# A change to a kernel

A Trainium2 kernel in Tile. Each change is traced through the code before it is run; then its result is given, and at the end why.

## The inputs

From the reference program:

~~~python
D_MODEL = 1024
BATCH = 1
SEQ = 2048
DEPTH = 2
N_EVEN = (DEPTH + 1) // 2
N_ODD = DEPTH // 2
NSA_HEADS = 8
NSA_KV_HEADS = 2
NSA_GROUP = NSA_HEADS // NSA_KV_HEADS
NSA_HEAD_DIM = 64
NSA_WIDTH = NSA_HEADS * NSA_HEAD_DIM
NSA_KV_WIDTH = NSA_KV_HEADS * NSA_HEAD_DIM
CMP_BLOCK = 32
CMP_STRIDE = 16
SLC_BLOCK = 64
SLC_TOPK = 8
WINDOW = 512
Q_BLOCK = 128
FORCE_BONUS = 1e4
NEG_INF = -1e30
SGU_GROUPS = 8
SGU_GROUP_DIM = 64
SGU_WIDTH = SGU_GROUPS * SGU_GROUP_DIM
SGU_CHUNK = 128
CONV_WIDTH = D_MODEL
CONV_KERNEL = 31
RMS_EPS = 1e-6
LN_EPS = 1e-5
EVEN_SPLIT_SIZES = (NSA_WIDTH, NSA_KV_WIDTH, NSA_KV_WIDTH, NSA_KV_WIDTH, NSA_KV_WIDTH,
                    NSA_KV_WIDTH, NSA_KV_WIDTH, 3 * NSA_HEADS, NSA_WIDTH,
                    SGU_WIDTH, SGU_WIDTH, SGU_WIDTH)
EVEN_IN_WIDTH = sum(EVEN_SPLIT_SIZES)
EVEN_MIX_WIDTH = NSA_WIDTH + SGU_WIDTH
kernel_name = "nsa_sgu_conformer_hybrid"
_first_inputs = setup_inputs
_narrow_inputs = setup_inputs
~~~

The reference program's inputs, by name, type and shape:

~~~text
x: float32 [1, 2048, 1024]
norm_pre: float32 [2, 1024]
norm_post: float32 [2, 1024]
even_w_in: float32 [1, 1024, 3352]
even_cmp_k_pe: float32 [1, 32, 64]
even_cmp_k_w1: float32 [1, 2048, 64]
even_cmp_k_w2: float32 [1, 64, 64]
even_cmp_v_pe: float32 [1, 32, 64]
even_cmp_v_w1: float32 [1, 2048, 64]
even_cmp_v_w2: float32 [1, 64, 64]
even_sgu_ln_g: float32 [1, 512]
even_sgu_ln_b: float32 [1, 512]
even_sgu_w: float32 [1, 8, 128, 128]
even_sgu_b: float32 [1, 8, 128]
even_w_out: float32 [1, 1024, 1024]
odd_w_in: float32 [1, 1024, 3072]
odd_dw_w: float32 [1, 31, 1024]
odd_dw_b: float32 [1, 1024]
odd_ln_g: float32 [1, 1024]
odd_ln_b: float32 [1, 1024]
odd_w_out: float32 [1, 1024, 1024]
~~~

## The kernel

This version passes the check below. Parts that the changes do not touch are left out, as marked.

~~~python
from contextlib import ExitStack
import concourse.bass as bass
import concourse.tile as tile
from concourse import mybir
from concourse.masks import make_identity
from concourse._compat import with_exitstack
F32 = mybir.dt.float32
F32R = mybir.dt.float32r
I32 = mybir.dt.int32
BF16 = mybir.dt.bfloat16
AF = mybir.ActivationFunctionType
ALU = mybir.AluOpType
AX = mybir.AxisListType
PSUM = bass.MemoryType.PSUM
DRAM = bass.MemoryType.DRAM
P = 128
S = 2048
D = 1024
KT = D // P
NT = S // P
HALF = 1024
NEG = -1e30
LOWEST = -3e38
PICKED = 1e30
TAPS = 31
RMS_EPS = 1e-6
LN_EPS = 1e-5
C_Q, C_KC, C_VC, C_KS, C_VS, C_KW, C_VW, C_G, C_ZA, C_U, C_V, C_ZB = (
    0, 512, 640, 768, 896, 1024, 1152, 1280, 1304, 1816, 2328, 2840)
def merge(a, na, b, nb):
    ia = ib = 0
    while a is not None or b is not None:
        if b is None or (a is not None and ia * nb <= ib * na):
            if next(a, merge) is merge:
                a = None
            ia += 1
        else:
            if next(b, merge) is merge:
                b = None
            ib += 1
class Trunk:
    def __init__(self, ctx, tc, args):
        self.tc, self.nc, self.a, self.ctx = tc, tc.nc, args, ctx
        self.n = 0
        self.turns = 0
    def name(self, s):
        self.n += 1
        return f"{s}_{self.n}"
    def pool(self, ctx, name, bufs=1, space=None):
        kw = {} if space is None else {"space": space}
        return ctx.enter_context(self.tc.tile_pool(name=name, bufs=bufs, **kw))
    def tile(self, pool, shape, dt, tag, bufs=None):
        kw = {} if bufs is None else {"bufs": bufs}
        return pool.tile(shape, dt, name=self.name(tag), tag=tag, **kw)
    def split(self, hi, lo, src, hi_eng, lo_eng):
        if hi_eng is self.nc.scalar:
            self.nc.scalar.copy(hi, src)
        else:
            hi_eng.tensor_copy(hi, src)
        lo_eng.tensor_tensor(lo, src, hi.bitcast(F32), ALU.subtract)
    def rstd(self, pool, out, mean_sq, eps):
        v = self.nc.vector
        shape = list(out.shape)
        x = self.tile(pool, shape, F32, "rs_x", 2)
        i = self.tile(pool, shape, I32, "rs_i", 2)
        t = self.tile(pool, shape, F32, "rs_t", 2)
        v.tensor_scalar(x, mean_sq, eps, None, ALU.add)
        v.tensor_scalar(i, x.bitcast(I32), 1, None, ALU.logical_shift_right)
        v.tensor_scalar(out.bitcast(I32), i, -1, 0x5F3759DF, ALU.mult, ALU.add)
        v.tensor_scalar(x, x, -0.5, None, ALU.mult)
        for _ in range(3):
            v.tensor_tensor(t, out, out, ALU.mult)
            v.tensor_tensor(t, t, x, ALU.mult)
            v.scalar_tensor_tensor(out, t, 1.5, out, ALU.add, ALU.mult)
    def load_w(self, pool, pieces):
        nc = self.nc
        n = sum(p.shape[1] for p in pieces)
        raw = self.tile(pool, [P, KT, n], F32, "wraw", 1)
# ... lines 79 to 83 left out
        hi = self.tile(pool, [P, KT, n], F32R, "whi")
        lo = self.tile(pool, [P, KT, n], F32R, "wlo")
        self.split(hi, lo, raw, nc.scalar, nc.gpsimd)
        return hi, lo
    def dense_T(self, w, c0, hs):
# ... lines 89 to 91 left out
        for hhi, hlo in hs:
            o = self.tile(self.ps, [P, 512], F32, "A")
            for k in range(KT):
                wk = slice(c0, c0 + P)
                nc.tensor.matmul(o, whi[:, k, wk], hhi[:, k], start=(k == 0), stop=False)
                nc.tensor.matmul(o, whi[:, k, wk], hlo[:, k], start=False, stop=False)
                nc.tensor.matmul(o, wlo[:, k, wk], hhi[:, k], start=False, stop=(k == KT - 1))
            outs.append(o)
        return outs
    def dense_N(self, out, h, t0, w, c0, n):
        nc = self.nc
        whi, wlo = w
        hhi, hlo = h
        for k in range(KT):
            nc.tensor.matmul(out, hhi[:, k, t0:t0 + P], whi[:, k, c0:c0 + n],
                             start=(k == 0), stop=False)
            nc.tensor.matmul(out, hhi[:, k, t0:t0 + P], wlo[:, k, c0:c0 + n],
                             start=False, stop=False)
            nc.tensor.matmul(out, hlo[:, k, t0:t0 + P], whi[:, k, c0:c0 + n],
                             start=False, stop=(k == KT - 1))
    def load_rows(self, pool, rows, tags=None, tag="xin", bufs=4):
        xs = []
        for j, r in enumerate(rows):
            if tags is None:
                x = self.tile(pool, [P, D], F32, tag, bufs)
            else:
                if j % 2 == 0:
                    pair = self.tile(pool, [P, 2, D], F32, tags[j // 2])
                x = pair[:, j % 2]
            self.nc.sync.dma_start(x, r)
            xs.append(x)
        return xs
    def normed_T(self, pool, xs, g, bufs, tags=("hhi", "hlo")):
        nc = self.nc
        hhi = self.tile(pool, [P, KT, 512], F32R, tags[0], bufs)
        hlo = self.tile(pool, [P, KT, 512], F32R, tags[1], bufs)
        ss = self.tile(pool, [P, 4], F32, "nss", 2)
        rs = self.tile(pool, [P, 4], F32, "nrs", 2)
        for j, x in enumerate(xs):
            junk = self.tile(pool, [P, D], BF16, "junk")
            nc.scalar.activation(junk, x, AF.Square, scale=1.0 / 32, accum_out=ss[:, j:j + 1])
        self.rstd(pool, rs, ss, RMS_EPS)
        for j, x in enumerate(xs):
            nc.vector.tensor_scalar(x, x, rs[:, j:j + 1], None, ALU.mult)
        for k in range(KT):
            pt = self.tile(self.ps, [P, 512], F32, "T", 2)
            for j in range(4):
                nc.tensor.transpose(pt[:, P * j:P * j + P], xs[j][:, P * k:P * k + P], self.ident)
            nc.scalar.activation(hhi[:, k], pt, AF.Copy, scale=g[:, k:k + 1])
            nc.vector.scalar_tensor_tensor(hlo[:, k], pt, g[:, k:k + 1], hhi[:, k].bitcast(F32),
                                           ALU.mult, ALU.subtract)
        return hhi, hlo
    def setup(self):
        nc, a = self.nc, self.a
        c = self.c = self.pool(self.ctx, "const")
        dr = self.dr = self.pool(self.ctx, "spill", 1, DRAM)
        self.q_d = dr.tile([2, 512, S], F32, name="q_d", tag="q_d")
        self.ksw_d = dr.tile([2, 256, S], F32, name="ksw_d", tag="ksw_d")
        self.vsw_d = dr.tile([S, 4, P], F32, name="vsw_d", tag="vsw_d")
        self.kvc_d = dr.tile([256, S], F32, name="kvc_d", tag="kvc_d")
        self.za_d = dr.tile([512, S], F32, name="za_d", tag="za_d")
        self.ab_d = dr.tile([D, S], F32, name="ab_d", tag="ab_d")
        self.x1_d = dr.tile([S, D], F32, name="x1_d", tag="x1_d")
        self.y_d = dr.tile([D, 8, 256], F32, name="y_d", tag="y_d")
        self.yc_d = dr.tile([D, 8, 256], F32, name="yc_d", tag="yc_d")
        self.z_d = dr.tile([D, 8, 256], F32, name="z_d", tag="z_d")
        self.dwr_d = dr.tile([D, 47], F32, name="dwr_d", tag="dwr_d")
        self.same = c.tile([P, 16], F32, name="same", tag="same")
        self.ident = c.tile([P, P], F32, name="ident", tag="ident")
        make_identity(nc, self.ident)
        nc.vector.tensor_reduce(self.same, self.ident.rearrange("q (j c) -> q c j", c=16), AX.X, ALU.add)
        self.gpre = c.tile([P, 2, KT], F32, name="gpre", tag="gpre")
    def load_gpre(self):
        for l in range(2):
            self.nc.sync.dma_start(self.gpre[:, l], self.a["norm_pre"][l].rearrange("(k p) -> p k", p=P))
    def setup_sgu(self, pool):
        nc, a = self.nc, self.a
        wn = self.tile(pool, [P, D], F32, "xin", 4).rearrange("p (g j) -> p g j", g=8)
# ... lines 170 to 172 left out
        self.sw_hi = pool.tile([P, 8, P], F32R, name="sw_hi", tag="sw_hi")
        self.sw_lo = pool.tile([P, 8, P], F32R, name="sw_lo", tag="sw_lo")
        for q in range(2):
            pt = self.tile(self.ps, [P, 512], F32, "T", 2)
# ... lines 177 to 180 left out
        self.sb = pool.tile([P, 8], F32, name="sb", tag="sb")
        nc.sync.dma_start(self.sb, a["even_sgu_b"][0].rearrange("g i -> i g"))
        self.sg = pool.tile([P, 2, 512], F32, name="sg", tag="sg")
# ... lines 184 to 186 left out
    def project(self, half):
        nc, a = self.nc, self.a
        W = a["even_w_in"][0]
# ... lines 190 to 192 left out
        rows = lambda s: [a["x"][0, r:r + P, :] for r in range(s, s + 512, P)]
# ... lines 194 to 201 left out
        def plain_T(w, c0, dst):
            for c, o in enumerate(self.dense_T(w, c0, hs)):
                st = self.tile(hp, [P, 512], F32, "stage", 4)
                nc.scalar.copy(st, o)
                nc.sync.dma_start(dst[:, t0 + 512 * c:t0 + 512 * c + 512], st)
        def split_T(w, c0, dst, f, scale):
            for c, o in enumerate(self.dense_T(w, c0, hs)):
                hi = self.tile(hp, [P, 512], F32R, "sthi", 2)
                lo = self.tile(hp, [P, 512], F32R, "stlo", 2)
                s = slice(t0 + 512 * c, t0 + 512 * c + 512)
                nc.scalar.mul(hi, o, scale)
                nc.vector.scalar_tensor_tensor(lo, o, scale, hi.bitcast(F32), ALU.mult, ALU.subtract)
                nc.sync.dma_start(dst[0, f:f + P, s], hi.bitcast(F32))
                nc.sync.dma_start(dst[1, f:f + P, s], lo.bitcast(F32))
        gvs = [self.tile(hp, [P, 4, 512], F32, "gv", 2) for _ in range(2)]
        wv.append(self.load_w(self.wp, [col(C_V + 256, 256)]))
        for i, w in enumerate(wv):
            for t in range(8):
                o = self.tile(self.ps, [P, 512], F32, "A")
# ... lines 221 to 227 left out
        for c in range(2):
            vhi = self.tile(hp, [P, 4, 512], F32R, "vhi")
            vlo = self.tile(hp, [P, 4, 512], F32R, "vlo")
            mv = self.tile(hp, [P, 4, 2], F32, "bmv", 2)
            rs = self.tile(hp, [P, 4], F32, "brs", 2)
            for t in range(4):
                st = self.tile(hp, [P, 6], F32, "bst", 2)
# ... lines 235 to 248 left out
            for g in range(8):
                o = self.tile(self.ps, [P, 512], F32, "A")
# ... lines 251 to 257 left out
        for t in range(8):
            o = self.tile(self.ps, [P, 512], F32, "A")
            self.dense_N(o[:, :280], hs[t // 4], P * (t % 4), w, 0, 280)
            kt = half * 8 + t
            st = self.tile(hp, [P, 4, P], F32R, "vstage", 2)
# ... lines 263 to 274 left out
        for i in range(4):
# ... lines 276 to 279 left out
            for c, o in enumerate(self.dense_T(wu, P * (i % 2), hs)):
                st = self.tile(hp, [P, 512], F32, "stage", 4)
                nc.scalar.activation(st, o, AF.Gelu_apprx_tanh)
                gu.append(st)
            for c, o in enumerate(self.dense_T(wz, P * (i % 2), hs)):
                st = gu[c]
                th = self.tile(hp, [P, 512], F32, "th", 2)
# ... lines 287 to 289 left out
                pt = self.tile(self.ps, [P, 512], F32, "T", 2)
# ... lines 291 to 296 left out
        for i in range(2):
            w = self.load_w(self.wp, [col(C_ZA + 256 * i, 256)])
            for j in range(2):
                f = 256 * i + P * j
                for c, o in enumerate(self.dense_T(w, P * j, hs)):
                    st = self.tile(hp, [P, 512], F32, "stage", 4)
                    th = self.tile(hp, [P, 512], F32, "th", 2)
# ... lines 304 to 307 left out
    def compress(self, pool):
# ... lines 309 to 312 left out
        w1s = self.tile(pool, [P, 2, 8, P], F32, "vlo")
        nc.gpsimd.memset(w1s, 0.0)
        for ty, nm in enumerate(("k", "v")):
            w2 = self.tile(pool, [P, P], F32, "w2")
            nc.gpsimd.memset(w2, 0.0)
            pe = self.tile(pool, [P, 32], F32, "pe")
# ... lines 319 to 322 left out
            o = self.tile(self.ps, [P, 512], F32, "A")
            src = self.tile(pool, [P, S], F32, "vhi")
            nc.sync.dma_start(src, self.kvc_d[P * ty:P * ty + P, :])
            w1d = a[f"even_cmp_{nm}_w1"][0].rearrange("(l d) e -> d l e", d=64)
            for l in range(32):
# ... lines 328 to 332 left out
                blk = self.tile(pool, [P, P], F32, "blk", 3)
                nc.vector.tensor_scalar(blk[:, :nb], src[:, l:l + 16 * nb - 15:16], pe[:, l:l + 1], None, ALU.add)
                nc.tensor.matmul(o[:, :nb], w1[:, l % 8], blk[:, :nb], start=(l == 0), stop=(l == 31))
            hs = self.tile(pool, [P, P], F32, "hs")
            th = self.tile(pool, [P, P], F32, "cth")
# ... lines 338 to 340 left out
            o2 = self.tile(self.ps, [P, 512], F32, "A")
# ... lines 342 to 354 left out
    def attention_consts(self, c):
        nc = self.nc
        self.winm = c.tile([P, 640], F32, name="winm", tag="winm")
# ... lines 358 to 362 left out
        self.cmpm = c.tile([P, 248], F32, name="cmpm", tag="cmpm")
# ... lines 364 to 367 left out
        self.rowok = c.tile([P, 1], F32, name="rowok", tag="rowok")
# ... lines 369 to 371 left out
        self.bonus = c.tile([P, NT, 32], F32, name="bonus", tag="bonus")
# ... lines 373 to 381 left out
    def load_q(self, qt):
        nc, ap = self.nc, self.ap_
        hi = self.tile(ap, [P, 8, P], F32R, "qhi", 3)
        lo = self.tile(ap, [P, 4, P], F32R, "qlo", 3)
        src = self.q_d[:, :, P * qt:P * qt + P].rearrange("y (h d) t -> y d h t", d=64)
        for g in range(2):
            r = slice(64 * g, 64 * g + 64)
            nc.sync.dma_start(hi[r].bitcast(F32), src[0])
            nc.sync.dma_start(lo[r].bitcast(F32), src[1, :, 4 * g:4 * g + 4])
        return hi, lo
    def load_kv(self, c):
        nc = self.nc
        s = slice(512 * c, 512 * c + 512)
        src = self.ksw_d[:, :, s].rearrange("x (y g d) t -> x g d y t", g=2, d=64)
        for g in range(2):
            r, q = slice(64 * g, 64 * g + 64), slice(64 - 64 * g, 128 - 64 * g)
            nc.sync.dma_start(self.K[r, :, g, s].bitcast(F32), src[0, g])
            nc.sync.dma_start(self.K[q, :, g, s].bitcast(F32), src[1, g])
        nc.sync.dma_start(self.V[:, 4 * c:4 * c + 4].bitcast(F32),
                          self.vsw_d[s].rearrange("(k p) y d -> p k y d", p=P))
    def scores(self, out, q, g, r, K, ks):
        nc = self.nc
        hi, lo = q
        rows = slice(64 * g, 64 * g + 64)
        nc.tensor.matmul(out, hi[:, 4 * g + r, :], K[:, g, ks], start=True, stop=False)
        nc.tensor.matmul(out, lo[rows, r, :], K[rows, g, ks], start=False, stop=True)
    def ttr(self, out, in0, mask, acc):
        self.nc.vector.tensor_tensor_reduce(out=out, in0=in0, in1=mask, scale=1.0, scalar=LOWEST,
                                            op0=ALU.add, op1=ALU.max, accum_out=acc)
    def stage_c(self, qt, g, q):
        nc, ap = self.nc, self.ap_
        Pc = self.tile(ap, [P, 4, P], F32, "Pc", 4)
        mx = self.tile(ap, [P, 4], F32, "cmx", 2)
        sm = self.tile(ap, [P, 4], F32, "csm", 2)
        o = self.tile(self.ps, [P, 4, P], F32, "A", 3)
# ... lines 417 to 429 left out
        if qt >= 4:
            pad = self.tile(ap, [P, 132], F32, "pad", 2)
            tmp = self.tile(ap, [P, P], F32, "ctmp", 2)
            imp = self.tile(ap, [P, 32], F32, "imp", 2)
            half = self.tile(ap, [P, 33], F32, "half", 2)
            top = self.tile(ap, [P, 8], F32, "top", 2)
            bm = self.tile(ap, [P, 32], F32, "bm", 4)
# ... lines 437 to 456 left out
    def stage_s(self, qt, g, pair, q, bm, out):
        nc, ap = self.nc, self.ap_
        mx = self.tile(ap, [P, 2, 2, 5], F32, "smx", 3)
        sm = self.tile(ap, [P, 2, 2], F32, "ssm", 3)
        nm = self.tile(ap, [P, 2, 2], F32, "nm", 3)
# ... lines 462 to 465 left out
        Ps = [self.tile(ap, [P, S], F32, "Ps", 4) for _ in range(2)]
        Pw = [self.tile(ap, [P, 640], F32, "Pw", 4) for _ in range(2)]
        out.append((Ps, Pw))
        for r in range(2):
# ... lines 470 to 472 left out
            for i, s in enumerate(range(w0, end, step)):
                o = self.tile(self.ps, [P, 512], F32, "A", 3)
# ... lines 475 to 480 left out
            for s in range(0, end, 512):
                e = min(s + 512, end)
                o = self.tile(self.ps, [P, 512], F32, "A", 3)
# ... lines 484 to 510 left out
    def stage_v(self, qt, g, pair, Pc, Ps, Pw):
        nc, ap = self.nc, self.ap_
        w0 = max(0, qt - 4)
        items = [([Pc[:, 2 * pair + r] for r in range(2)], self.Vc[:, g])]
        for k in range(w0, qt + 1):
            items.append(([Pw[r][:, P * (k - w0):P * (k - w0) + P] for r in range(2)], self.V[:, k, 2 + g]))
        for k in range(qt + 1):
            items.append(([Ps[r][:, P * k:P * k + P] for r in range(2)], self.V[:, k, g]))
        O = self.tile(self.ps, [P, 256], F32, "O", 1)
        def turn(i):
            two = items[i:i + 2]
            n = 256 * len(two)
            pt = self.tile(self.ps, [P, 512], F32, "T", 4)
            for j, (ps, _) in enumerate(two):
                for r in range(2):
                    c = 256 * j + P * r
                    nc.tensor.transpose(pt[:, c:c + P], ps[r], self.ident)
            hi = self.tile(ap, [P, 512], F32R, "pth", 5)
            lo = self.tile(ap, [P, 512], F32R, "ptl", 5)
            self.turns += 1
            if self.turns % 5:
                self.split(hi[:, :n], lo[:, :n], pt[:, :n], nc.scalar, nc.vector)
            else:
                raw = self.tile(ap, [P, 512], F32, "ptr", 2)
                nc.scalar.copy(raw[:, :n], pt[:, :n])
                nc.scalar.copy(hi[:, :n], pt[:, :n])
                nc.gpsimd.tensor_tensor(lo[:, :n], raw[:, :n], hi[:, :n].bitcast(F32), ALU.subtract)
            return hi, lo
        LAG = 6
        ready = {}
        for i in range(0, len(items) + LAG, 2):
            if i < len(items):
                ready[i] = turn(i)
            i -= LAG
            if i >= 0:
                hi, lo = ready.pop(i)
                for j, (_, v) in enumerate(items[i:i + 2]):
                    c = slice(256 * j, 256 * j + 256)
                    nc.tensor.matmul(O, v, hi[:, c], start=(i + j == 0), stop=False)
                    nc.tensor.matmul(O, v, lo[:, c], start=False, stop=(i + j == len(items) - 1))
            yield
        f = 256 * g + P * pair
        hd = lambda t: t.rearrange("(h d) t -> d h t", d=64)
        t = self.tile(ap, [64, 256], F32, "osum", 2)
        nc.scalar.copy(t, O[64:128, :])
        nc.vector.tensor_tensor(t, O[0:64, :], t, ALU.add)
        nc.sync.dma_start(hd(self.ab_d[f:f + P, P * qt:P * qt + P]), t.rearrange("d (h t) -> d h t", t=P))
        yield
    def attention(self):
        order = [*range(NT)]
        units = [(qt, g, p) for qt in order for g in range(2) for p in range(2)]
        q, c, loaded = {}, {}, [0]
        def front(i):
            if i >= len(units):
                return
            qt, g, p = units[i]
            if p == 0:
                if g == 0:
                    while loaded[0] <= qt // 4:
                        self.load_kv(loaded[0])
                        loaded[0] += 1
                    q[qt] = self.load_q(qt)
                c[qt, g] = self.stage_c(qt, g, q[qt])
        front(0)
        front(2)
        prev = None
        for i, (qt, g, p) in enumerate(units):
            if p == 0:
                front(i + 4)
            out = []
            n_s = 2 * (1 + (2 if qt >= 4 else 1) + (qt + 4) // 4)
            s = self.stage_s(qt, g, p, q[qt], c[qt, g][1], out)
            if prev is None:
                for _ in s:
                    pass
            else:
                pq = prev[0]
                n_v = (1 + pq + 1 + min(pq, 4) + 1 + 1) // 2 + 3
                merge(s, n_s, self.stage_v(*prev), n_v)
            prev = (qt, g, p, c[qt, g][0], *out[0])
        for _ in self.stage_v(*prev):
            pass
    def wout_pieces(self, W, raws, places):
        nc = self.nc
        w = {}
        for i in range(4):
            n, h = divmod(i, 2)
            raw = self.tile(*raws[i][:1], [P, 4, 512], F32, raws[i][1])
            nc.sync.dma_start(raw, W[512 * h:512 * h + 512, 512 * n:512 * n + 512]
                              .rearrange("(k p) n -> p k n", p=P))
            w[n, h] = [self.tile(pool, [P, 4, 512], F32R, tag) for pool, tag in places[i]]
            self.split(*w[n, h], raw, nc.scalar, nc.gpsimd)
        return w
    def out_project(self, lhs, w, gpost, scale, resid, write):
        nc, pool = self.nc, self.lp
        x = self.tile(pool, [P, D], F32, "x", 5)
        nc.sync.dma_start(x, resid)
        ss = self.tile(pool, [P, 2], F32, "oss", 2)
        rs = self.tile(pool, [P, 1], F32, "ors", 2)
        junk = self.tile(pool, [P, D], BF16, "junk")
        t = self.tile(pool, [P, D], F32, "yn")
        hhi, hlo = lhs
        ys = []
        for n in range(2):
            y = self.tile(self.ps, [P, 512], F32, "A")
            for k in range(KT):
                wh, wl = (part[:, k % 4] for part in w[n, k // 4])
                nc.tensor.matmul(y, hhi[:, k], wh, start=(k == 0), stop=False)
                nc.tensor.matmul(y, hhi[:, k], wl, start=False, stop=False)
                nc.tensor.matmul(y, hlo[:, k], wh, start=False, stop=(k == KT - 1))
            nc.scalar.activation(junk[:, 512 * n:512 * n + 512], y, AF.Square, scale=scale / 32,
                                 accum_out=ss[:, n:n + 1])
            ys.append(y)
        nc.vector.tensor_tensor(ss[:, 0:1], ss[:, 0:1], ss[:, 1:2], ALU.add)
        self.rstd(pool, rs, ss[:, 0:1], RMS_EPS)
        for n, y in enumerate(ys):
            c = slice(512 * n, 512 * n + 512)
            nc.vector.scalar_tensor_tensor(t[:, c], y, rs, gpost[:, c], ALU.mult, ALU.mult)
        nc.gpsimd.tensor_tensor(x, x, t, ALU.add)
        nc.sync.dma_start(write, x)
        return x
    def load_gpost(self, l, scale):
        g = self.tile(self.lp, [P, D], F32, "gpost")
        self.nc.sync.dma_start(g, self.a["norm_post"][l:l + 1, :].to_broadcast([P, D]))
        if scale != 1.0:
            self.nc.vector.tensor_scalar(g, g, scale, None, ALU.mult)
        return g
    def chunk_tags(self, c):
        return f"h{2 * c}", f"h{2 * c + 1}"
    def out1(self, inner):
        nc, a, lp = self.nc, self.a, self.lp
        w = self.wout_pieces(a["even_w_out"][0], [(lp, f"h{i}") for i in range(4)],
                             [[(inner, f"w{i}h"), (inner, f"w{i}l")] for i in range(4)])
        gpost = self.load_gpost(0, 1.0)
        hs, xs = [], []
        for i in range(NT):
            s = P * i
            raw = self.tile(lp, [P, 12, P], F32, ("wraw", "whiA", "wloA")[(i + 2) % 3])
            nc.sync.dma_start(raw[:, 0:8], self.ab_d[:, s:s + P].rearrange("(k p) t -> p k t", p=P))
            nc.sync.dma_start(raw[:, 8:12], self.za_d[:, s:s + P].rearrange("(k p) t -> p k t", p=P))
            nc.vector.tensor_tensor(raw[:, 0:4], raw[:, 0:4], raw[:, 8:12], ALU.mult)
            lhs = [self.tile(lp, [P, KT, P], F32R, "b4", 5) for _ in range(2)]
            self.split(*lhs, raw[:, 0:8], nc.scalar, nc.vector)
            if i in (4, 8):
                tags = self.chunk_tags(len(hs))
                norm = xs
                xs = []
            else:
                norm = None
            xs.append(self.out_project(lhs, w, gpost, 1.0, a["x"][0, s:s + P, :], self.x1_d[s:s + P, :]))
            if norm:
                hs.append(self.normed_T(lp, norm, self.gpre[:, 1], 1, tags))
        return hs
    def layer1_in(self, inner, half, hs, conv=None):
        nc, a, pool = self.nc, self.a, self.lp
        W = a["odd_w_in"][0]
        m0 = half * P
        by_phase = lambda t, c: t[:, :, 64 * c:64 * c + 64].rearrange("q p m -> q m p")
        flat = lambda t: t.rearrange("q (m p) -> q m p", p=8)
        self.piece = getattr(self, "piece", 0)
        def load(pieces):
            i, self.piece = self.piece, self.piece + 1
            raw = self.tile(pool, [P, KT, 256], F32, "wraw")
            o = 0
            for p in pieces:
                w = p.shape[1]
                nc.sync.dma_start(raw[:, :, o:o + w], p.rearrange("(k p) n -> p k n", p=P))
                o += w
            where, tag = ((pool, "A"), (inner, "B"))[i % 2]
            hi = self.tile(where, [P, KT, 256], F32R, "whi" + tag)
            lo = self.tile(where, [P, KT, 256], F32R, "wlo" + tag)
            self.split(hi, lo, raw, nc.scalar, nc.gpsimd)
            return hi, lo
        def gated(k):
            w = load([W[:, i * D + P * k:i * D + P * k + P] for i in range(2)])
            yt = self.tile(pool, [P, 8, P], F32, "b4", 5)
            th = self.tile(pool, [P, 2, 512], F32, "b4", 5)
            for c, o in enumerate(self.dense_T(w, P, hs)):
                nc.scalar.activation(th[:, c], o, AF.Tanh, scale=0.5)
            for c, o in enumerate(self.dense_T(w, 0, hs)):
                nc.vector.scalar_tensor_tensor(by_phase(yt, c), flat(th[:, c]), 1.0, flat(o),
                                               ALU.add, ALU.mult)
            nc.sync.dma_start(self.y_d[P * k:P * k + P, :, m0:m0 + P], yt)
        def zgate(k):
            w = load([W[:, 2 * D + P * k:2 * D + P * k + 256]])
            st = [self.tile(pool, [P, 8, P], F32, "b4", 5) for _ in range(2)]
            for c in range(2):
                th = self.tile(pool, [P, 2, 512], F32, "b4", 5)
                for j in range(2):
                    o, = self.dense_T(w, P * j, hs[c:c + 1])
                    nc.scalar.activation(th[:, j], o, AF.Tanh, scale=0.5)
                    nc.vector.scalar_tensor_tensor(by_phase(st[j], c), flat(th[:, j]), 1.0, flat(o),
                                                   ALU.add, ALU.mult)
            for j in range(2):
                nc.sync.dma_start(self.z_d[P * (k + j):P * (k + j) + P, :, m0:m0 + P], st[j])
        for k in range(KT):
            gated(k)
            if conv and k:
                conv(k - 1)
        zgate(0)
        if conv:
            conv(KT - 1)
        yield
        for k in range(2, KT, 2):
            zgate(k)
            yield
    def load_hs(self):
        return [self.normed_T(self.lp, self.load_rows(self.lp, [self.x1_d[r:r + P, :] for r in range(s, s + 512, P)],
                                                      tag="x", bufs=5),
                              self.gpre[:, 1], 1, self.chunk_tags(c))
                for c, s in enumerate((HALF, HALF + 512))]
    def conv_setup(self, c):
        nc, a = self.nc, self.a
        nq = 47
        dwn = self.tile(c, [P, D], F32, "xin", 4)[:TAPS]
        nc.sync.dma_start(dwn, a["odd_dw_w"][0])
        rev = self.tile(c, [TAPS, nq], F32, "rev")
# ... lines 728 to 730 left out
        dwr = self.tile(c, [P, KT, nq], F32, "dwr")
        for k in range(KT):
            o = self.tile(self.ps, [P, 512], F32, "A")
# ... lines 734 to 736 left out
    def conv_bias(self, pool, tmp):
        nc = self.nc
        b = self.tile(tmp, [P, KT], F32, "cb_in")
        nc.sync.dma_start(b, self.a["odd_dw_b"][0].rearrange("(k p) -> p k", p=P))
        out = self.tile(pool, [P, 8, KT], F32, "cb")
        o = self.tile(self.ps, [P, 512], F32, "A")
        for g in range(8):
            sel = self.tile(tmp, [P, 8, 16], F32, "cb_sel", 2)
            nc.vector.tensor_copy(sel, self.ident[:, None, 16 * g:16 * g + 16].to_broadcast([P, 8, 16]))
            nc.tensor.matmul(o[:, 8 * g:8 * g + 8], sel.rearrange("q p c -> q (p c)"), b, start=True, stop=True)
        nc.scalar.copy(out.rearrange("q g k -> q (g k)"), o[:, :64])
        self.cb = out
    def conv(self, pool, k):
        nc = self.nc
        nq = 47
        wt = self.tile(pool, [P, 8, 40], F32, "wt")
        for p in range(8):
            nc.sync.dma_start(wt[16 * p:16 * p + 16], self.dwr_d[P * k:P * k + P, 7 - p:nq - p]
                              .rearrange("(g c) q -> c g q", c=16))
        wh = self.tile(pool, [P, 8, 40], F32R, "wh", 2)
        wl = self.tile(pool, [P, 8, 40], F32R, "wl", 2)
        self.split(wh, wl, wt, nc.vector, nc.vector)
        cols = lambda t, g: t[:, g].bitcast(F32)[:, :, None].to_broadcast([P, 40, 16])
        chan = self.same[:, None, :].to_broadcast([P, 40, 16])
        shape = lambda t: t.rearrange("q j (x c) -> q (j x) c", c=16)
        by_row = lambda d, p: d[P * k:P * k + P, p, :].rearrange("(g c) m -> c g m", c=16)
        raw = self.tile(pool, [P, 8, 260], F32, "yraw")
        nc.gpsimd.memset(raw[:, :, 0:4], 0.0)
        for p in range(8):
            nc.sync.dma_start(raw[16 * p:16 * p + 16, :, 4:], by_row(self.y_d, p))
        hi = self.tile(pool, [P, 8, 260], F32R, "yhi")
        lo = self.tile(pool, [P, 8, 260], F32R, "ylo")
        for g2 in range(0, 8, 2):
            s2 = slice(g2, g2 + 2)
            self.split(hi[:, s2], lo[:, s2], raw[:, s2], nc.scalar, nc.vector)
            o = self.tile(self.ps, [P, 2, 256], F32, "A")
            for i in range(2):
                g = g2 + i
                ch = self.tile(pool, [P, 5, P], F32R, "ch", 2)
                cl = self.tile(pool, [P, 5, P], F32R, "cl", 2)
                nc.vector.tensor_tensor(shape(ch), cols(wh, g), chan, ALU.mult)
                nc.vector.tensor_tensor(shape(cl), cols(wl, g), chan, ALU.mult)
                n = 0
                for j in range(5):
                    s = slice(4 - j, 260 - j)
                    for w, y in ((ch, hi), (ch, lo), (cl, hi)):
                        nc.tensor.matmul(o[:, i], w[:, j], y[:, g, s], start=(n == 0), stop=(n == 14))
                        n += 1
                nc.scalar.activation(raw[:, g, 4:], o[:, i], AF.Identity, bias=self.cb[:, g, k:k + 1])
        for p in range(8):
            nc.sync.dma_start(by_row(self.yc_d, p), raw[16 * p:16 * p + 16, :, 4:])
    def layer1_consts(self):
        nc, a, pool = self.nc, self.a, self.lp
        cv = self.tile(pool, [P, 2, KT], F32, "cv")
        for i, nm in enumerate(("odd_ln_g", "odd_ln_b")):
            nc.sync.dma_start(cv[:, i], a[nm][0].rearrange("(k p) -> p k", p=P))
        self.hcv = self.tile(pool, [P, 2, KT], F32, "hcv")
        nc.vector.tensor_scalar(self.hcv, cv, 0.5, None, ALU.mult)
        self.mean1 = self.tile(pool, [P, P], F32, "mean1")
        nc.gpsimd.memset(self.mean1, 1.0 / D)
    def chunk2(self, d, c, q):
        h, p = c // 4, 2 * (c % 4)
        return d[512 * q:512 * q + 512, p:p + 2, P * h:P * h + P].rearrange("(k c) p m -> c k p m", c=P)
    def gated_norm(self, c):
        nc, pool = self.nc, self.lp
        v = nc.vector
        b4 = lambda: self.tile(pool, [P, 4, 256], F32, "b4", 5)
        wide = lambda t: t[:, None, :].to_broadcast([P, 4, 256])
        Y = [self.tile(pool, [P, 4, 256], F32, "x", 5) for _ in range(2)]
        for q in range(2):
            for i in range(4):
                h, p = c // 4, 2 * (c % 4)
                r = P * (4 * q + i)
                nc.sync.dma_start(Y[q][:, i].rearrange("c (p m) -> c p m", p=2),
                                  self.yc_d[r:r + P, p:p + 2, P * h:P * h + P])
        def mean(s):
            v.tensor_tensor(s[:, 0:2], s[:, 0:2], s[:, 2:4], ALU.add)
            v.tensor_tensor(s[:, 0], s[:, 0], s[:, 1], ALU.add)
            o = self.tile(self.ps, [P, 512], F32, "T", 2)
            nc.tensor.matmul(o[:, :256], self.mean1, s[:, 0], start=True, stop=True)
            return o[:, :256]
        s = b4()
        v.tensor_tensor(s, Y[0], Y[1], ALU.add)
        m = mean(s)
        sq = []
        for y in Y:
            v.tensor_tensor(y, y, wide(m), ALU.subtract)
            sq.append(b4())
            nc.scalar.activation(sq[-1], y, AF.Square)
        nc.gpsimd.tensor_tensor(sq[0], sq[0], sq[1], ALU.add)
        var = mean(sq[0])
        rs = self.tile(self.w2, [P, 256], F32, "lrs", 2)
        v.tensor_scalar(rs, var, LN_EPS, None, ALU.add)
        v.reciprocal(rs, rs)
        nc.scalar.sqrt(rs, rs)
        for q, y in enumerate(Y):
            z = b4()
            for i in range(4):
                h, p = c // 4, 2 * (c % 4)
                r = P * (4 * q + i)
                nc.sync.dma_start(z[:, i].rearrange("c (p m) -> c p m", p=2),
                                  self.z_d[r:r + P, p:p + 2, P * h:P * h + P])
            v.tensor_tensor(y, y, wide(rs), ALU.mult)
            for i in range(4):
                k = 4 * q + i
                nc.gpsimd.tensor_scalar(y[:, i], y[:, i], self.hcv[:, 0, k:k + 1], self.hcv[:, 1, k:k + 1],
                                        ALU.mult, ALU.add)
            t = b4()
            nc.scalar.activation(t, y, AF.Tanh)
            v.scalar_tensor_tensor(y, t, 1.0, y, ALU.add, ALU.mult)
            v.tensor_tensor(y, y, z, ALU.mult)
        return Y
    def gated_split(self, c, Y):
        nc = self.nc
        hi, lo = (self.tile(self.lp, [P, KT, 256], F32R, t) for t in self.chunk_tags(c % 2))
        for q, y in enumerate(Y):
            s = slice(4 * q, 4 * q + 4)
            self.split(hi[:, s], lo[:, s], y, nc.scalar, nc.vector)
        return hi, lo
    def out2(self, c, lhs, w, gpost):
        rows = lambda d: d.rearrange("(m p) d -> p m d", p=8)
        for i in range(2):
            h, p = c // 4, 2 * (c % 4) + i
            tok = lambda d: rows(d)[p, P * h:P * h + P, :]
            ts = slice(P * i, P * i + P)
            self.out_project([t[:, :, ts] for t in lhs], w, gpost, 0.5, tok(self.x1_d), tok(self.a["out"][0]))
    def tail(self):
        with ExitStack() as ctx:
            self.ps = self.pool(ctx, "ps2", 6, PSUM)
            lp = self.lp = self.pool(ctx, "late")
            with ExitStack() as c1:
                hs = self.out1(self.pool(c1, "o1"))
            inner = self.pool(ctx, "l1")
            self.layer1_consts()
            with ExitStack() as c2:
                self.conv_bias(lp, self.pool(c2, "cbs"))
            for _ in self.layer1_in(inner, 0, hs):
                pass
            c2 = ctx.enter_context(ExitStack())
            cp = self.pool(c2, "conv")
            z = self.layer1_in(inner, 1, self.load_hs(), lambda k: self.conv(cp, k))
            next(z)
            c2.close()
            wp = self.w2 = self.pool(ctx, "w2")
            next(z)
            Y = [self.gated_norm(0)]
            next(z)
            places = [[(wp, f"w{i}h"), (wp, f"w{i}l")] for i in range(3)] + [[(lp, "whiA"), (lp, "wloA")]]
            w = self.wout_pieces(self.a["odd_w_out"][0], [(lp, "wraw")] * 4, places)
            gpost = self.load_gpost(1, 0.5)
            Y.append(self.gated_norm(1))
            next(z)
            n = 8
            lhs = self.gated_split(0, Y[0])
            for c in range(n):
                if c + 1 < n:
                    nxt = self.gated_split(c + 1, Y[c + 1])
                if c + 2 < n:
                    Y.append(self.gated_norm(c + 2))
                self.out2(c, lhs, w, gpost)
                lhs = nxt
    def run(self):
        self.setup()
        mid = self.ctx.enter_context(ExitStack())
        c = self.pool(mid, "mid")
        self.Kc = c.tile([P, 2, P], F32R, name="Kc", tag="Kc")
        self.Vc = c.tile([P, 2, P], F32R, name="Vc", tag="Vc")
        self.gates = c.tile([P, NT, 24], F32, name="gates", tag="gates")
        with ExitStack() as ctx:
            self.ps = self.pool(ctx, "ps1", 4, PSUM)
            self.hp = self.pool(ctx, "hp")
            self.wp = self.pool(ctx, "wp", 2)
            for half in range(2):
                self.project(half)
            self.conv_setup(self.hp)
        with ExitStack() as ctx:
            kv = self.pool(ctx, "kv")
            self.K = kv.tile([P, 2, 2, S], F32R, name="K", tag="K")
            self.V = kv.tile([P, NT, 4, P], F32R, name="V", tag="V")
            with ExitStack() as c1:
                self.ps = self.pool(c1, "psa", 4, PSUM)
                self.ap_ = self.pool(c1, "attn")
                self.attention_consts(self.ap_)
                self.attention()
        mid.close()
        self.tail()
_INS = ["x", "norm_pre", "norm_post", "even_w_in", "even_cmp_k_pe", "even_cmp_k_w1", "even_cmp_k_w2",
        "even_cmp_v_pe", "even_cmp_v_w1", "even_cmp_v_w2", "even_sgu_ln_g", "even_sgu_ln_b",
        "even_sgu_w", "even_sgu_b", "even_w_out", "odd_w_in", "odd_dw_w", "odd_dw_b", "odd_ln_g",
        "odd_ln_b", "odd_w_out"]
@with_exitstack
def trunk_kernel(ctx: ExitStack, tc: tile.TileContext, args):
    Trunk(ctx, tc, args).run()
def kernel(**inputs):
# ... lines 931 to 935 left out
    for name in _INS:
        v = np.ascontiguousarray(inputs[name])
        arrays[f"in_{name}_dram"] = v
        args[name] = nc.dram_tensor(f"in_{name}_dram", v.shape, mybir.dt.from_np(v.dtype),
                                    kind="ExternalInput").ap()
    args["out"] = nc.dram_tensor("out_0_dram", (1, S, D), F32, kind="ExternalOutput").ap()
# ... lines 942 to 946 left out
~~~

## The check

Each version is built for the chip and then run in the instruction-level simulator with its race detector on. The run must end, and the outputs must be finite and agree with the reference within bounds. A version can fail by a data race, a semaphore race, a deadlock, NaN or inf, wrong values, a read of memory that it has not written, or a refusal by the build. The simulator fills memory that was never written with NaN and refuses most reads of bytes that still belong to an earlier tile. Tile gives a tile its slot at its first write; tiles of one tag take their slots in the order in which the code first writes them, while other ready work may be reordered; a deadlock over slots is found when the kernel is built.

## Change 1, to the kernel above

~~~diff
--- before.py
+++ after.py
@@ -27,6 +27,12 @@
 LN_EPS = 1e-5
 C_Q, C_KC, C_VC, C_KS, C_VS, C_KW, C_VW, C_G, C_ZA, C_U, C_V, C_ZB = (
     0, 512, 640, 768, 896, 1024, 1152, 1280, 1304, 1816, 2328, 2840)
+class Halves:
+    def __init__(self, parts):
+        self.parts = parts
+    def __getitem__(self, i):
+        p, k, *rest = i
+        return self.parts[k // 4][(p, k % 4, *rest)]
 def merge(a, na, b, nb):
     ia = ib = 0
     while a is not None or b is not None:
@@ -123,8 +129,9 @@
         return xs
     def normed_T(self, pool, xs, g, bufs, tags=("hhi", "hlo")):
         nc = self.nc
-        hhi = self.tile(pool, [P, KT, 512], F32R, tags[0], bufs)
-        hlo = self.tile(pool, [P, KT, 512], F32R, tags[1], bufs)
+        n = 2 * KT // len(tags)
+        parts = [self.tile(pool, [P, n, 512], F32R, t, bufs) for t in tags]
+        hhi, hlo = parts if len(tags) == 2 else (Halves(parts[0:2]), Halves(parts[2:4]))
         ss = self.tile(pool, [P, 4], F32, "nss", 2)
         rs = self.tile(pool, [P, 4], F32, "nrs", 2)
         for j, x in enumerate(xs):
@@ -603,12 +610,6 @@
         return w
     def out_project(self, lhs, w, gpost, scale, resid, write):
         nc, pool = self.nc, self.lp
-        x = self.tile(pool, [P, D], F32, "x", 5)
-        nc.sync.dma_start(x, resid)
-        ss = self.tile(pool, [P, 2], F32, "oss", 2)
-        rs = self.tile(pool, [P, 1], F32, "ors", 2)
-        junk = self.tile(pool, [P, D], BF16, "junk")
-        t = self.tile(pool, [P, D], F32, "yn")
         hhi, hlo = lhs
         ys = []
         for n in range(2):
@@ -618,9 +619,17 @@
                 nc.tensor.matmul(y, hhi[:, k], wh, start=(k == 0), stop=False)
                 nc.tensor.matmul(y, hhi[:, k], wl, start=False, stop=False)
                 nc.tensor.matmul(y, hlo[:, k], wh, start=False, stop=(k == KT - 1))
+            ys.append(y)
+            yield
+        x = self.tile(pool, [P, D], F32, "x", 5)
+        nc.sync.dma_start(x, resid)
+        ss = self.tile(pool, [P, 2], F32, "oss", 2)
+        rs = self.tile(pool, [P, 1], F32, "ors", 2)
+        junk = self.tile(pool, [P, D], BF16, "junk")
+        t = self.tile(pool, [P, D], F32, "yn")
+        for n, y in enumerate(ys):
             nc.scalar.activation(junk[:, 512 * n:512 * n + 512], y, AF.Square, scale=scale / 32,
                                  accum_out=ss[:, n:n + 1])
-            ys.append(y)
         nc.vector.tensor_tensor(ss[:, 0:1], ss[:, 0:1], ss[:, 1:2], ALU.add)
         self.rstd(pool, rs, ss[:, 0:1], RMS_EPS)
         for n, y in enumerate(ys):
@@ -628,7 +637,7 @@
             nc.vector.scalar_tensor_tensor(t[:, c], y, rs, gpost[:, c], ALU.mult, ALU.mult)
         nc.gpsimd.tensor_tensor(x, x, t, ALU.add)
         nc.sync.dma_start(write, x)
-        return x
+        yield x
     def load_gpost(self, l, scale):
         g = self.tile(self.lp, [P, D], F32, "gpost")
         self.nc.sync.dma_start(g, self.a["norm_post"][l:l + 1, :].to_broadcast([P, D]))
@@ -636,10 +645,10 @@
             self.nc.vector.tensor_scalar(g, g, scale, None, ALU.mult)
         return g
     def chunk_tags(self, c):
-        return f"h{2 * c}", f"h{2 * c + 1}"
+        return [f"h{4 * c + i}" for i in range(4)]
     def out1(self, inner):
         nc, a, lp = self.nc, self.a, self.lp
-        w = self.wout_pieces(a["even_w_out"][0], [(lp, f"h{i}") for i in range(4)],
+        w = self.wout_pieces(a["even_w_out"][0], [(lp, f"h{i}") for i in range(4, 8)],
                              [[(inner, f"w{i}h"), (inner, f"w{i}l")] for i in range(4)])
         gpost = self.load_gpost(0, 1.0)
         hs, xs = [], []
@@ -657,7 +666,8 @@
                 xs = []
             else:
                 norm = None
-            xs.append(self.out_project(lhs, w, gpost, 1.0, a["x"][0, s:s + P, :], self.x1_d[s:s + P, :]))
+            *_, x = self.out_project(lhs, w, gpost, 1.0, a["x"][0, s:s + P, :], self.x1_d[s:s + P, :])
+            xs.append(x)
             if norm:
                 hs.append(self.normed_T(lp, norm, self.gpre[:, 1], 1, tags))
         return hs
@@ -701,19 +711,15 @@
                     nc.scalar.activation(th[:, j], o, AF.Tanh, scale=0.5)
                     nc.vector.scalar_tensor_tensor(by_phase(st[j], c), flat(th[:, j]), 1.0, flat(o),
                                                    ALU.add, ALU.mult)
+                    yield
             for j in range(2):
                 nc.sync.dma_start(self.z_d[P * (k + j):P * (k + j) + P, :, m0:m0 + P], st[j])
         for k in range(KT):
             gated(k)
             if conv and k:
                 conv(k - 1)
-        zgate(0)
-        if conv:
-            conv(KT - 1)
-        yield
-        for k in range(2, KT, 2):
-            zgate(k)
-            yield
+        for k in range(0, KT, 2):
+            yield from zgate(k)
     def load_hs(self):
         return [self.normed_T(self.lp, self.load_rows(self.lp, [self.x1_d[r:r + P, :] for r in range(s, s + 512, P)],
                                                       tag="x", bufs=5),
@@ -797,69 +803,85 @@
     def chunk2(self, d, c, q):
         h, p = c // 4, 2 * (c % 4)
         return d[512 * q:512 * q + 512, p:p + 2, P * h:P * h + P].rearrange("(k c) p m -> c k p m", c=P)
-    def gated_norm(self, c):
+    def gated_norm(self, c, slots, hand):
         nc, pool = self.nc, self.lp
         v = nc.vector
         b4 = lambda: self.tile(pool, [P, 4, 256], F32, "b4", 5)
         wide = lambda t: t[:, None, :].to_broadcast([P, 4, 256])
-        Y = [self.tile(pool, [P, 4, 256], F32, "x", 5) for _ in range(2)]
-        for q in range(2):
+        if c < 2:
+            Y = [self.tile(pool, [P, 4, 256], F32, "x", 5) for _ in range(2)]
+        else:
+            y = self.tile(slots[0], [P, 8, 256], F32, slots[1])
+            Y = [y[:, 0:4], y[:, 4:8]]
+        h, p = c // 4, 2 * (c % 4)
+        def load(dst, src, q):
             for i in range(4):
-                h, p = c // 4, 2 * (c % 4)
                 r = P * (4 * q + i)
-                nc.sync.dma_start(Y[q][:, i].rearrange("c (p m) -> c p m", p=2),
-                                  self.yc_d[r:r + P, p:p + 2, P * h:P * h + P])
-        def mean(s):
+                nc.sync.dma_start(dst[:, i].rearrange("c (p m) -> c p m", p=2),
+                                  src[r:r + P, p:p + 2, P * h:P * h + P])
+        def fold(s):
             v.tensor_tensor(s[:, 0:2], s[:, 0:2], s[:, 2:4], ALU.add)
             v.tensor_tensor(s[:, 0], s[:, 0], s[:, 1], ALU.add)
+        def mean(s):
             o = self.tile(self.ps, [P, 512], F32, "T", 2)
             nc.tensor.matmul(o[:, :256], self.mean1, s[:, 0], start=True, stop=True)
             return o[:, :256]
+        for q in range(2):
+            load(Y[q], self.yc_d, q)
+        yield
         s = b4()
         v.tensor_tensor(s, Y[0], Y[1], ALU.add)
+        fold(s)
         m = mean(s)
+        yield
         sq = []
         for y in Y:
             v.tensor_tensor(y, y, wide(m), ALU.subtract)
             sq.append(b4())
             nc.scalar.activation(sq[-1], y, AF.Square)
         nc.gpsimd.tensor_tensor(sq[0], sq[0], sq[1], ALU.add)
+        yield
+        fold(sq[0])
         var = mean(sq[0])
+        yield
         rs = self.tile(self.w2, [P, 256], F32, "lrs", 2)
         v.tensor_scalar(rs, var, LN_EPS, None, ALU.add)
         v.reciprocal(rs, rs)
         nc.scalar.sqrt(rs, rs)
+        yield
+        if c < 2:
+            zs = [b4(), b4()]
+        else:
+            z = self.tile(pool, [P, 8, 256], F32, f"h{6 + c % 2}")
+            zs = [z[:, 0:4], z[:, 4:8]]
+        for q in range(2):
+            load(zs[q], self.z_d, q)
+        ts = []
         for q, y in enumerate(Y):
-            z = b4()
-            for i in range(4):
-                h, p = c // 4, 2 * (c % 4)
-                r = P * (4 * q + i)
-                nc.sync.dma_start(z[:, i].rearrange("c (p m) -> c p m", p=2),
-                                  self.z_d[r:r + P, p:p + 2, P * h:P * h + P])
             v.tensor_tensor(y, y, wide(rs), ALU.mult)
             for i in range(4):
                 k = 4 * q + i
-                nc.gpsimd.tensor_scalar(y[:, i], y[:, i], self.hcv[:, 0, k:k + 1], self.hcv[:, 1, k:k + 1],
-                                        ALU.mult, ALU.add)
-            t = b4()
-            nc.scalar.activation(t, y, AF.Tanh)
+                nc.scalar.activation(y[:, i], y[:, i], AF.Identity, scale=self.hcv[:, 0, k:k + 1],
+                                     bias=self.hcv[:, 1, k:k + 1])
+            ts.append(b4())
+            nc.scalar.activation(ts[q], y, AF.Tanh)
+        yield
+        for y, t, z in zip(Y, ts, zs):
             v.scalar_tensor_tensor(y, t, 1.0, y, ALU.add, ALU.mult)
-            v.tensor_tensor(y, y, z, ALU.mult)
-        return Y
-    def gated_split(self, c, Y):
-        nc = self.nc
-        hi, lo = (self.tile(self.lp, [P, KT, 256], F32R, t) for t in self.chunk_tags(c % 2))
+            nc.gpsimd.tensor_tensor(y, y, z, ALU.mult)
+        yield
+        hi, lo = (self.tile(pool, [P, KT, 256], F32R, f"h{2 * (c % 2) + i}") for i in range(2))
         for q, y in enumerate(Y):
             s = slice(4 * q, 4 * q + 4)
-            self.split(hi[:, s], lo[:, s], y, nc.scalar, nc.vector)
-        return hi, lo
-    def out2(self, c, lhs, w, gpost):
+            self.split(hi[:, s], lo[:, s], y, nc.scalar, nc.gpsimd)
+        hand[c] = hi, lo
+        yield
+    def out2(self, c, i, lhs, w, gpost):
         rows = lambda d: d.rearrange("(m p) d -> p m d", p=8)
-        for i in range(2):
-            h, p = c // 4, 2 * (c % 4) + i
-            tok = lambda d: rows(d)[p, P * h:P * h + P, :]
-            ts = slice(P * i, P * i + P)
-            self.out_project([t[:, :, ts] for t in lhs], w, gpost, 0.5, tok(self.x1_d), tok(self.a["out"][0]))
+        h, p = c // 4, 2 * (c % 4) + i
+        tok = lambda d: rows(d)[p, P * h:P * h + P, :]
+        ts = slice(P * i, P * i + P)
+        return self.out_project([t[:, :, ts] for t in lhs], w, gpost, 0.5, tok(self.x1_d), tok(self.a["out"][0]))
     def tail(self):
         with ExitStack() as ctx:
             self.ps = self.pool(ctx, "ps2", 6, PSUM)
@@ -875,26 +897,40 @@
             c2 = ctx.enter_context(ExitStack())
             cp = self.pool(c2, "conv")
             z = self.layer1_in(inner, 1, self.load_hs(), lambda k: self.conv(cp, k))
-            next(z)
+            step = lambda g, n=1: [next(g, None) for _ in range(n)]
+            step(z, 2)
+            self.conv(cp, KT - 1)
             c2.close()
             wp = self.w2 = self.pool(ctx, "w2")
-            next(z)
-            Y = [self.gated_norm(0)]
-            next(z)
+            n = 8
+            hand = {}
+            own = [None] * 2 + [(lp, "wraw"), (inner, "whiB"), (inner, "wloB"), (lp, "h4"), (lp, "h5"), (lp, "wraw")]
+            ln = [self.gated_norm(c, own[c], hand) for c in range(n)]
             places = [[(wp, f"w{i}h"), (wp, f"w{i}l")] for i in range(3)] + [[(lp, "whiA"), (lp, "wloA")]]
+            zs = lambda: step(z)
+            l = lambda c: c < n and step(ln[c])
+            step(z, 4)
+            l(0), zs(), l(0), l(1), zs(), l(0), l(1), zs(), l(0), zs(), l(0), l(1), zs()
             w = self.wout_pieces(self.a["odd_w_out"][0], [(lp, "wraw")] * 4, places)
             gpost = self.load_gpost(1, 0.5)
-            Y.append(self.gated_norm(1))
-            next(z)
-            n = 8
-            lhs = self.gated_split(0, Y[0])
+            l(0), l(1), l(2), zs(), l(0), l(1), l(2), zs(), l(1), zs(), l(2), zs(), zs()
+            l(0), l(1), l(2), l(3), l(3), l(4)
             for c in range(n):
-                if c + 1 < n:
-                    nxt = self.gated_split(c + 1, Y[c + 1])
-                if c + 2 < n:
-                    Y.append(self.gated_norm(c + 2))
-                self.out2(c, lhs, w, gpost)
-                lhs = nxt
+                t = [self.out2(c, i, hand[c], w, gpost) for i in range(2)]
+                step(t[0])
+                l(c + 2)
+                l(c + 1)
+                l(c + 3)
+                step(t[0])
+                l(c + 2)
+                step(t[0])
+                step(t[1])
+                l(c + 3)
+                l(c + 2)
+                step(t[1])
+                l(c + 4)
+                step(t[1])
+                l(c + 5)
     def run(self):
         self.setup()
         mid = self.ctx.enter_context(ExitStack())
~~~

### Trace

1. The diff, hunk by hunk.
- `Halves` maps index k to part `k // 4`, row `k % 4`.
- `normed_T`: two tags give [P,8,512] tiles, and four tags give four [P,4,512] tiles of 8 KiB per partition.
- `out_project` becomes a generator with three yields (two matmul halves, then x). The x, oss, ors, junk and yn tiles are made after the matmuls.
- `chunk_tags` returns h0..h3 or h4..h7. The raws in `out1` move to h4..h7.
- `out1` unpacks the generator with `*_, x`.
- `layer1_in`: `zgate` yields inside its j loop, and conv(7) moves to `tail`.
- `gated_norm` becomes eight stages. For c >= 2, Y is one 8 KiB tile under `own[c]`, z is under h6/h7, and the split goes to h0..h3.
- `gated_norm` also moves the affine to the scalar engine, and the product with z and the lo split to gpsimd.
- `out2` returns one generator per i.
- `tail` is a hand-written interleave of z, ln and out2.

2. `Halves`. `hhi[:, k]` arrives as (slice, k). k=0 gives parts[0][:,0], k=4 gives parts[1][:,0], k=7 gives parts[1][:,3]. `hhi` takes parts 0 and 1, `hlo` takes parts 2 and 3. The matmul operand is [P,512] as before. `n = 2 * KT // len(tags)` is 8 for two tags and 4 for four. Every k is covered, so the indexing closes.

3. Space. Four h tags of 16 KiB become eight of 8 KiB, 64 KiB either way. `y` and `z` for c >= 2 are 8*256*4 = 8 KiB, as are wraw, whiB, wloB and the h tags. There is no growth here.

4. `out1`. The raws sit in h4..h7 and are released after the weight split. hs[0] is made at i=4 in h0..h3, hs[1] at i=8 in h4..h7. `*_, x` exhausts the generator and takes the last yield, x. At i=4 the four held x tiles plus the new one make 5 of 5, and `normed_T` of the four follows without needing a sixth. This closes.

5. `out_project` order. y0 and y1 of tag A (6 banks) stay unread until the third step. In `tail`, t[0] finishes before t[1] starts, so two banks are held at a time. `ss` columns 0 and 1 are both written before the add. This closes.

6. Engine legality. `nc.gpsimd.tensor_tensor(y, y, z, ...)` and the gpsimd lo split touch SBUF tiles only. The Identity activation takes [P,1] scale and bias from `hcv` in SBUF. PSUM means are read by vector only. No illegal operand appears.

7. Counts for z. Each `zgate` yields four times: zgate(0) is yields 1-4, zgate(2) 5-8, zgate(4) 9-12, zgate(6) 13-16. Its `load` runs before its first yield. `step(z, 2)` reaches 2 and `step(z, 4)` reaches 6. The first interleave line has five `zs()`, reaching 11. The second line has five more: 12 after the first `l(2)`, then 13, 14, 15, 16.

8. Counts for ln. Chunk 0 gets 5+2+1 = 8 steps before `hand[0]` is read. Chunk 1 gets 3+3+1, then `l(c + 1)` at c=0, making 8 before `hand[1]`. Chunk 2 gets 3+1, then 3 at c=0 and 1 at c=1, making 8. A later chunk, such as 6, gets 1+1+2+3+1 = 8. No `hand` key is missing.

9. Early b4 pressure (5 slots). At yield 7 st0, st1 and th are live; chunk 0's s makes 4. At yield 8 th is done; sq0 and sq1 make 4. At yield 11 st0, st1, th and chunk 1's sq0 make 4. Up to there it fits.

10. `wout_pieces` after yield 11 writes piece 3 to whiA. Who holds whiA? Pieces number 12 in half 0, then 12..19 for gated and 20..23 for zgate, so zgate(4) is piece 22, tag A, with yield 12 still to trace. Does the write block it? Yield 12 needs an A bank, `th[:, 1]` and st[1]; th already has its slot and none of these depends on the new whiA. It can run ahead, whiA is then released, and the fourth wraw raw goes too. No cycle arises here.

11. Tag wraw in pool `late` has one slot (`bufs=1`, and `tile(...)` passes none). Its writers in code order after yield 11 are the four wout raws, then the first `l(2)`, then the load of zgate(6) at yield 13, and later chunk 7's y. The first `l(2)` runs stage 1 of chunk 2: `own[2]` is `(lp, "wraw")`, so `y = self.tile(slots[0], [P, 8, 256], F32, slots[1])` is written by `load(Y[q], self.yc_d, q)`. zgate(6) then does `raw = self.tile(pool, [P, KT, 256], F32, "wraw")`. First writes of one tag keep code order, so this raw waits for chunk 2's y to be released.

12. When is that y released? Its last reader is stage 8 of chunk 2, `self.split(hi[:, s], lo[:, s], y, nc.scalar, nc.gpsimd)`, traced at c=1. It writes h0 and h1 (2*(2%2)+i). Each has one slot. Writers of h0 in order: hs[0] part 0 from `load_hs`, chunk 0's hi, chunk 2's hi. So hs[0] must be released first.

13. When is hs[0] released? Its last readers are zgate(6) with c=0, `self.dense_T(w, P * j, hs[c:c + 1])`, yields 13 and 14. The weight w comes from `self.split(hi, lo, raw, ...)`, and raw is the tile waiting in step 11. Can reordering break the ring? raw waits for y, y waits for chunk 2's split, the split waits for h0, h0 waits for hs[0], hs[0] waits for the zgate(6) matmuls, and those wait for raw. Every link is a data dependency or a single-slot tag, so no order satisfies it. A second ring exists: chunk 2's z uses h6, held by hs[1] until zgate(6) with c=1.

14. Separate fault: 16 steps leave z suspended at yield 16, and nothing in the later loop steps it. The DMA after the c loop, `nc.sync.dma_start(self.z_d[P * (k + j):...], st[j])` for k=6 in half 1, is never traced. z_d rows 768..1023, m 128..255, stay unwritten, yet chunks 4..7 load them (h = 1). That would be an unwritten read, but only if the kernel could be built and run that far.

15. Remaining places. Conv(7) follows gated(7), its y_d input is complete, and cp closes after it. All of yc_d is traced as written before chunk 0 loads it.

16. Lines left out include part of `dense_T`; its printed loop shows the reads of w and hs, which is enough. The slot ring of steps 11-13 is certain on every schedule and met when the kernel is built. The missing z_d store of step 14 comes later, in the run. The forecast is a deadlock over slots found by the build, on wraw against h0.

Verdict before the run: it deadlocks (chance of passing: 2 in 100).

### Result

The version deadlocked.

~~~text
DeadlockException: Deadlock detected!
Tile h6_4351_23123 (needed by I-23124, InstDMACopy from kernel.py::820) is waiting for a slot of tag 'h6' of pool 'late' (bufs=1); all of that tag's slots are held by h6_3952_19733.
Tile h7_4383_23344 (needed by I-23345, InstDMACopy from kernel.py::820) is waiting for a slot of tag 'h7' of pool 'late' (bufs=1); all of that tag's slots are held by h7_3953_19734.
Tile h4_4375_23268 (needed by I-23269, InstDMACopy from kernel.py::820) is waiting for a slot of tag 'h4' of pool 'late' (bufs=1); all of that tag's slots are held by h4_3950_19731.
Tile h5_4407_23489 (needed by I-23490, InstDMACopy from kernel.py::820) is waiting for a slot of tag 'h5' of pool 'late' (bufs=1); all of that tag's slots are held by h5_3951_19732.
Tile x_4367_23239 (needed by I-23240, InstDMACopy from kernel.py::625) is waiting for a slot of tag 'x' of pool 'late' (bufs=5); all of that tag's slots are held by x_4270_22560, x_4271_22561, x_4276_22604, x_4277_22605, x_4354_23146.
Tile h0_4337_23018 (needed by I-23020, InstTensorCopy from kernel.py::63) is waiting for a slot of tag 'h0' of pool 'late' (bufs=1); all of that tag's slots are held by h0_3925_19633.
Tile wraw_4320_22869 (needed by I-22870, InstDMACopy from kernel.py::687) is waiting for a slot of tag 'wraw' of pool 'late' (bufs=1); all of that tag's slots are held by wraw_4315_22817.
If the tiles on a line above must be live at the same time, raise bufs= for their tag or give some of them another tag.
  line 978, in kernel: with tile.TileContext(nc, schedule_with_timeline_sim=True) as tc:
~~~

## Trying a fix

Steps 11 to 13 found the ring: wraw_4320, zgate(6)'s raw, waits behind wraw_4315, chunk 2's y, while h0_4337 waits behind h0_3925, held by hs[0]. The repair tried here traces zgate(6)'s load before `l(2)`, and adds the seventeenth z step that step 14 found missing.

~~~diff
--- before.py
+++ after.py
@@ -914,6 +914,6 @@
             w = self.wout_pieces(self.a["odd_w_out"][0], [(lp, "wraw")] * 4, places)
             gpost = self.load_gpost(1, 0.5)
-            l(0), l(1), l(2), zs(), l(0), l(1), l(2), zs(), l(1), zs(), l(2), zs(), zs()
-            l(0), l(1), l(2), l(3), l(3), l(4)
+            l(0), l(1), zs(), l(0), l(1), zs(), l(2), zs(), l(2), zs(), zs(), zs(), l(1)
+            l(0), l(1), l(2), l(2), l(3), l(3), l(4)
             for c in range(n):
                 t = [self.out2(c, i, hand[c], w, gpost) for i in range(2)]
~~~

The load at yield 13 now precedes chunk 2's y, so zgate(6) can finish and release hs; the last `zs()` traces its store. Each chunk keeps its number of steps. Chunk 1's stage 6 now finds no z tile in b4, and its four tiles end before chunk 2's squares. The risk is chunk 0's stage 6, where six b4 tiles overlap in code order, but their releases need no later b4 tile. Wrong values hidden so far remain possible. Chance of passing: 85 in 100.

The patched version passed the check.

The pass confirms that the slot ring is gone and the outputs agree; the patched version was not run on a chip. The patch cures both faults. No run tested apart its later places for chunk 1's stage 6 and chunk 2's stage 3, which now follow the last step of z in code order. In the forecast "six b4 tiles overlap in code order" is false: it is eight.

## Why change 1 failed

The deciding rule is the stated first-write order: a tag's first writes keep code order, and with one slot the later tile waits for the earlier one's release. Before the change each `next(z)` ran a whole zgate, load to store. Chunk 2's `gated_norm` was traced after the last of them, with `Y` under tag x.

The second fault's rule is Python's: code after a generator's last yield runs only if the generator is resumed once more. Here that code is the store into `z_d`.

On a chip. The build stops while the instructions are being ordered, so no program exists and nothing reaches a chip.

The trace in hindsight. The forecast of a deadlock was right, and steps 11 to 13 decided it. Besides the ring on `wraw` and h0, the message prints the h6 wait of the second ring.

The recount agrees: z ends at 16 steps, and chunks 0, 1, 2 and 6 get 8 steps each.

The second fault, step 14's missing `z_d` store, was never reached in the failing version. The patched version lacks it: 2+4+5+6 = 17 steps, so the store is traced. Step 16 rests on `dense_T`, partly left out, and only for reads that its printed loop shows.

To carry over. When a hand-written interleave gives a long-lived tile a single-slot tag that an unfinished producer still uses, list that tag's first writes in code order and follow the earlier tile's release until it ends or returns to the waiting one. Count the steps of each generator too, including the one that runs the code after its last yield.
